# A change to a kernel

A Trainium2 kernel in raw Bass. Each change is traced through the code before it is run; then its result is given, and at the end why.

## The inputs

From the reference program:

~~~python
D_MODEL = 1024
BATCH = 1
SEQ = 1024
DEPTH = 1
DEC_BATCH = 8
DEC_SEQ = 1
PAST_LEN = 2048
PAGE_SIZE = 128
NSA_HEADS = 8
NSA_KV_HEADS = 2
NSA_GROUP = NSA_HEADS // NSA_KV_HEADS
HEAD_DIM = 64
ROPE_DIM = HEAD_DIM // 4
ROPE_THETA = 500000.0
CMP_BLOCK = 32
CMP_STRIDE = 16
SEL_BLOCK = 64
SEL_TOPN = 16
WINDOW = 512
Q_BLOCK = 128
FORCE_BONUS = 1000.0
N_NSA_ROWS = 4
DN_HEADS = 4
DN_HEAD_DIM = 128
DN_WIDTH = DN_HEADS * DN_HEAD_DIM
DN_CONV = 4
DN_CHUNK = 64
N_GROUPS = 4
EXPERTS_PER_GROUP = 8
N_EXPERTS = N_GROUPS * EXPERTS_PER_GROUP
TOP_K = 2
D_EXPERT = 512
MOE_BLOCK = 128
EPS = 1e-6
NSA_Q_COLS = NSA_HEADS * HEAD_DIM
NSA_KV_COLS = NSA_KV_HEADS * HEAD_DIM
SPLIT_SIZES = (NSA_Q_COLS,) + (NSA_KV_COLS,) * 6 + (NSA_HEADS * 3, 3 * DN_WIDTH, DN_HEADS, DN_HEADS, DN_WIDTH, D_MODEL, D_MODEL)
IN_COLS = sum(SPLIT_SIZES)
kernel_name = 'hybrid_nsa_gdn_hmoe_step'
~~~

The reference program's inputs, by name, type and shape:

~~~text
x_prompt: float32 [1, 1024, 1024]
x_sample: float32 [8, 1, 1024]
cache_nsa: float32 [1, 160, 128, 4, 2, 64]
page_table: int32 [8, 16]
state_win: float32 [1, 8, 512, 2, 2, 64]
state_dn_conv: float32 [1, 8, 3, 1536]
state_dn_S: float32 [1, 8, 4, 128, 128]
norm_mix: float32 [1, 1024]
w_in: float32 [1, 1024, 5408]
q_norm: float32 [1, 64]
k_norm: float32 [1, 3, 64]
cmp_pos: float32 [1, 2, 32, 64]
w_cmp: float32 [1, 2, 32, 64, 64]
dn_conv_w: float32 [1, 4, 1536]
dn_A_log: float32 [1, 4]
dn_dt_bias: float32 [1, 4]
dn_norm: float32 [1, 128]
w_proj_a: float32 [1, 512, 1024]
w_proj_b: float32 [1, 512, 1024]
w_out: float32 [1, 1024, 1024]
norm_ffn: float32 [1, 1024]
w_router_g: float32 [1, 1024, 4]
b_router_g: float32 [1, 4]
w_router_e: float32 [1, 1024, 32]
b_router_e: float32 [1, 32]
w_gate: float32 [1, 32, 1024, 512]
w_up: float32 [1, 32, 1024, 512]
w_down: float32 [1, 32, 512, 1024]
~~~

## The kernel

This version passes the check below. Parts that the changes do not touch are left out, as marked.

~~~python
from contextlib import ExitStack
import numpy as np
import concourse.bass as bass
from concourse import mybir
BF16 = mybir.dt.bfloat16
F32 = mybir.dt.float32
I32 = mybir.dt.int32
ALU = mybir.AluOpType
ACT = mybir.ActivationFunctionType
AX = mybir.AxisListType
P = 128
D = 1024
KD = D // P
TP = 1024
TS = 8
TT = TP + TS
NT = TP // P
# ... lines 18 to 21 left out
NH, NKV, HD = 8, 2, 64
# ... lines 23 to 25 left out
NE, NG, EPG = 32, 4, 8
# ... lines 27 to 29 left out
NCP = 63
NCS = 127
NSEL = 33
MAXBLK = 48
# ... lines 34 to 38 left out
def constants():
    cols, where, at = [], {}, 0
    def put(name, a):
        nonlocal at
        full = np.zeros((P, int(np.prod(a.shape[1:]))), np.float32)
        full[:a.shape[0]] = a.reshape(a.shape[0], -1)
        cols.append(full)
        where[name] = (at, full.shape[1])
        at += full.shape[1]
    i = np.arange(P)
# ... lines 49 to 54 stand in the diff
    put("lower", np.where(i[None, :] < i[:, None], -BIG, 0.0))
    b = np.arange(64)
    put("ident64", (i[:, None] % 64 == b[None, :]) * 1.0)
    for s in (1, 2, 4, 8, 16, 32):
        m = (b[:, None] // (2 * s) == b[None, :] // (2 * s)) & (b[:, None] // s % 2 == 1) & (b[None, :] // s % 2 == 0)
        put(f"level{s}", np.tile(m, (2, 1)) * 1.0)
    inv = (np.float32(500000.0) ** (-np.arange(ROT, dtype=np.float32) / np.float32(ROT))).astype(np.float32)
    def angles(pos):
        return (pos.astype(np.float32)[..., None] * inv).astype(np.float32)
    pos = np.concatenate([np.arange(TP).reshape(NT, P), np.full((1, P), PAST)]).T
    put("cos", np.cos(angles(pos)))
    put("sin", np.sin(angles(pos)))
    put("ccos", np.cos(angles(16 * i + 31)))
    put("csin", np.sin(angles(16 * i + 31)))
    put("causal", np.where(i[None, :] > i[:, None], -BIG, 0.0))
    put("edge", np.where(i[None, :] <= i[:, None], -BIG, 0.0))
    n = np.arange(64)
    put("cmpmask", np.where(16 * n[None, None, :] + 31 > np.arange(TP).reshape(NT, P).T[:, :, None], -BIG, 0.0))
    put("cmpvalid", (i[:, None] >= 31) * 1.0)
    n, s = np.arange(NCS), np.arange(NSEL)
    put("ovl", ((16 * n[:, None] <= 64 * s + 63) & (16 * n[:, None] + 31 >= 64 * s)) * 1.0)
    put("bonus", np.tile(np.where((s == 0) | (s == 32) | (s == 31), 1000.0, 0.0), (64, 1)))
    h = np.arange(64)
    put("group", (h[:, None] // 4 == h[None, :] // 4) * 1.0)
    put("seq", (h[:, None] // 8 == np.arange(8)[None, :]) * 1.0)
    put("eid", np.tile(np.arange(NE, dtype=np.float32), (P, 1)))
    put("blk", np.tile(128.0 * np.arange(NT + 1), (P, 1)))
    put("blkid", np.tile(1.0 * np.arange(MAXBLK), (P, 1)))
    put("tokvalid", (i[:, None] < TS) * 1.0)
    tok = np.arange(9 * P).reshape(9, P).T
    put("tok", np.stack([tok - TT] * 2, 2))
    return np.concatenate(cols, axis=1).astype(np.float32), where
# ... lines 87 to 107 left out
class Region:
    def __init__(self, L, start, end):
        self.L, self.start, self.end = L, start, end
    def __call__(self, name, shape, dt=F32):
        size = int(np.prod(shape[1:])) * (2 if dt == mybir.dt.bfloat16 else 4)
# ... lines 113 to 117 left out
A_HT = BASE
A_CONST = A_HT + KD * TT * 4
A_OB = A_CONST + ((CONST.shape[1] * 4 + 31) // 32) * 32
A_R = A_OB + DH * TT * 4
A_RS = A_R + NT * RW * 4
A_DN = A_RS + RW * 4
A_OA = A_DN + 12 * TT * 4
A_FREE = A_OA + DH * TT * 4
A_QT = A_DN
A_KT = A_QT + 4 * TT * 4
A_MID = A_KT + 4 * TT * 4
A_END = 229344
THIRDS = [(TT // 3 * i, TT // 3) for i in range(3)]
# ... lines 131 to 141 left out
def block_project(nc, L, PS, C, constants_in, table, x_p, x_s, norm_gain, w_in, hT, R, Rs, dnT, state_conv, conv_w, A_log, dt_bias, q_norm, k_norm, state_win, ab_p, ab_s,
# ... lines 143 to 146 left out
    with ctx:
        sem = L.signals.named("p_")
        w_loaded = [sem(f"w_loaded{i}") for i in range(2)]
        mm_done, act_copied = sem("mm"), sem("act_copied")
        rows_loaded, rows_tp, tail_tp, tail_copied, conv_done, silu_done, sq_done, sum_done, sum_copied, root_done, bcast_done, unit_done = map(
            sem, ("rows_loaded", "rows_tp", "tail_tp", "tail_copied", "conv", "silu", "sq", "sum", "sum_copied", "root", "bcast", "unit"))
# ... lines 153 to 158 stand in the diff
        x4, junk, xn, rms, rs, ng = (N(n, [P] + d) for n, d in (("x", [4, D]), ("junk", [D]), ("xn", [2, D]), ("rms", [16]), ("rs", [16]), ("norm_gain", [KD])))
        sizes = [P] * NT + [TS]
        HEAD = WHERE["ones"][0]
        w = [L.at("w0", A_OB, [P, KD, 512]), L.at("w1", A_OA, [P, KD, 512])]
        wv = w_in.rearrange("(k p) n -> p k n", p=P)
        F = Region(L, A_FREE, A_END - 512)
        acc = F("conv_acc", [P, 2, TT])
        rows = L.at("conv_rows", A_FREE, [NR, NC * P])
        rot = [L.at(f"q_rot{i}", A_FREE + 2048 * i, [P, NT, 8, ROT]) for i in range(4)]
        samp = F("conv_samp", [P, 2, 4, TS])
        rn = F("conv_rn", [P, 72])
        gain = F("q_gain", [P, 3, HD])
        ss, mean, r = (F("q_" + n, [P, NT + 1, 12]) for n in ("ss", "mean", "r"))
# ... lines 172 to 177 stand in the diff
        loads += [([(Z0, MA0)], RZ)]
        units, first = [], []
        for c, (pieces, at) in enumerate(loads):
# ... lines 181 to 187 stand in the diff
                        dst = dst.rearrange("p (j g d) -> p g j d", g=NKV, d=HD)
                    units.append((c, n, width, None, t, dst))
            else:
                for m in range(4):
# ... lines 192 to 197 stand in the diff
            counts.append(done[c % 2])
        DN = 3
        Z = 6
        silu_at = {}
        for c in range(NC):
            j, x = c // 4, c % 4
            silu_at[first[DN + j + 1] + (3 * x + 2 if j < 2 else x + 1)] = c
        sum_at = {i + 2: c for i, c in silu_at.items() if c < 8}
        norms = [(c, j, t0, n) for c in range(8) for j, (t0, n) in enumerate(((0, 512), (512, 512), (TP, TS)))]
        norm_at = {first[Z] + 3 + k: range(4 * k, 4 * k + 4) for k in range(6)}
        cases = [(c, P, R[:, c, :]) for c in range(NT)] + [(NT, TS, Rs[:, :])]
        spans = ((P, 0, NT), (TS, NT, NT + 1))
        heads = lambda x, at, n: x[:, at:at + n * HD].rearrange("p (h d) -> p h d", d=HD)
# ... lines 211 to 213 left out
        def _(sp):
# ... lines 215 to 233 left out
            sp.dma_start(table[:, HEAD:], constants_in[:, HEAD:]).then_inc(table_loaded, 16)
# ... lines 235 to 238 left out
            sp.dma_start(gain[:, 0, :], q_norm.unsqueeze(0).to_broadcast([P, HD])).then_inc(gain_loaded, 16)
            sp.dma_start(gain[:, 1, :], k_norm[0].unsqueeze(0).to_broadcast([P, HD])).then_inc(gain_loaded, 16)
            sp.dma_start(gain[:, 2, :], k_norm[1].unsqueeze(0).to_broadcast([P, HD])).then_inc(gain_loaded, 16)
# ... lines 242 to 250 left out
            sp.wait_ge(tail_copied, 3)
# ... lines 252 to 255 left out
        def _(pe):
            def rows_of_taps():
                pe.wait_ge(rows_loaded, 32)
                for c in range(NC):
                    ins = nc.tensor.transpose(PS[4][:, c * NR:(c + 1) * NR], rows[0:NR, c * P:(c + 1) * P], C["ident"][0:NR, 0:NR])
# ... lines 261 to 266 stand in the diff
                    ins = nc.tensor.transpose(PS[7][0:3 + TS, x * P:(x + 1) * P], dnT[:, 4 * j + x, TP - 3:TT], C["ident"])
                ins.then_inc(tail_tp, 1)
            def sums(c):
                pe.wait_ge(sq_done, c + 1)
                for t in range(NT + 1):
                    n = P if t < NT else TS
                    ins = nc.tensor.matmul(PS[4][0:n, 8 * t + c:8 * t + c + 1], acc[:, c % 2, t * P:t * P + n], C["ones"][:, 0:1], start=True, stop=True)
                ins.then_inc(sum_done, 1)
            def spread(u):
                c, j, t0, n = norms[u]
                if u == 0:
                    pe.wait_ge(root_done, 2)
                if u >= 2:
                    pe.wait_ge(unit_done, u - 1)
                out = PS[5 + u % 2]
                if j < 2:
                    for t in range(4):
                        k = 8 * (4 * j + t) + c
                        ins = nc.tensor.transpose(out[:, t * P:(t + 1) * P], rn[:, k:k + 1].to_broadcast([P, P]), C["ident"])
# ... lines 286 to 288 left out
            def turn(t):
                pe.wait_ge(xn_ready, t + 1)
                if t >= 2:
                    pe.wait_ge(ht_done, t - 1)
                n = sizes[t]
                for k in range(KD):
# ... lines 295 to 300 stand in the diff
            seen = -1
            for i, (c, m_rows, n, m, t, _) in enumerate(units):
                if c == 0:
                    pe.wait_ge(ht_done, t + 1)
                if c != seen:
                    pe.wait_ge(w_loaded[c % 2], counts[c])
                    seen = c
# ... lines 308 to 313 stand in the diff
                        lhsT, rhs = w[c % 2][:, k, m * P:(m + 1) * P], hT[:, k, t:t + n]
                    ins = nc.tensor.matmul(PS[i % 4][0:m_rows, 0:n], lhsT, rhs, start=(k == 0), stop=(k == KD - 1))
# ... lines 316 to 321 stand in the diff
                if i - 1 in first[DN + 1:]:
                    last_rows(first.index(i - 1) - DN - 1)
                if i in sum_at:
                    sums(sum_at[i])
# ... lines 326 to 329 left out
        def _(act):
            act.dma_start(ng[:, :], norm_gain.rearrange("(k p) -> p k", p=P), allow_slow_non_contiguous=True).then_inc(ng_loaded, 16)
            def decay_steps():
# ... lines 333 to 335 left out
                for i, (n, t, a, b, out) in enumerate(decays):
# ... lines 337 to 346 left out
                    act.wait_ge(squares_done, t)
                nc.scalar.activation(junk[0:n, :], x4[0:n, t % 4, :], ACT.Square, accum_out=rms[0:n, t:t + 1]).then_inc(squares_done, 1)
            for t in range(5):
                square(t)
# ... lines 351 to 359 stand in the diff
                    decay_steps()
                if i in silu_at:
                    x = silu_at[i]
                    act.wait_ge(tail_tp, x // 4 + 1)
# ... lines 364 to 366 left out
        def _(pool):
            pool.wait_ge(head_loaded, 16)
            for t, n in enumerate(sizes):
                pool.wait_ge(squares_done, t + 1)
                pool.tensor_scalar(rms[0:n, t:t + 1], rms[0:n, t:t + 1], 1.0 / D, EPS, ALU.mult, ALU.add).then_inc(msq_done, 1)
# ... lines 372 to 378 stand in the diff
                    ins = nc.gpsimd.tensor_tensor(sq[0:n, c % 2, slot:slot + h, :], heads(x, at, h), heads(x, at, h), ALU.mult)
                ins.then_inc(qsq_done, 1)
            pool.wait_ge(mean_done, 2)
            for n, a, b in spans:
                nc.gpsimd.tensor_tensor(r[0:n, a:b, :], mean[0:n, a:b, :], C["mhalf"][0:n, 0:1].unsqueeze(2).to_broadcast([n, b - a, 12]), ALU.pow).then_inc(r_done, 1)
            pool.wait_ge(gain_ready, 1)
            for c, n, x in cases:
                pool.wait_ge(x_done, c + 1)
                for i, (at, h, slot) in enumerate(GROUPS):
                    ins = nc.gpsimd.tensor_tensor(heads(x, at, h), heads(x, at, h), gain[0:n, i:i + 1, :].to_broadcast([n, h, HD]), ALU.mult)
# ... lines 389 to 396 left out
        def _(dve):
            step = Steps(dve, dve_step)
            def columns(t):
                n = sizes[t]
                dve.wait_ge(turned, t + 1)
                for j in range(2):
                    ins = nc.vector.tensor_tensor(
                        hT[:, 4 * j:4 * j + 4, t * P:t * P + n],
# ... lines 405 to 407 left out
            def normed_columns():
                dve.wait_ge(ng_loaded, 16)
                for t, n in enumerate(sizes):
# ... lines 411 to 413 left out
                    nc.vector.tensor_scalar(xn[0:n, t % 2, :], x4[0:n, t % 4, :], rs[0:n, t:t + 1], None, ALU.mult).then_inc(xn_ready, 1)
                    if t >= 1:
                        columns(t - 1)
                columns(NT)
# ... lines 418 to 423 stand in the diff
                    step(nc.vector.tensor_scalar(zz, yy, -1.0, None, ALU.mult))
                    step(nc.vector.tensor_tensor(zz, zz, yy, ALU.min))
                    dve.wait_ge(act_step, 2 * i + 3)
                    step(nc.vector.scalar_tensor_tensor(yy, yy, 0.0, zz, ALU.max, ALU.add))
                    step(nc.vector.tensor_tensor(yy, yy, par[0:n, 0:4].unsqueeze(1).to_broadcast([n, t, 4]), ALU.mult))
                    step(nc.vector.tensor_scalar(out[0:n, :, 0:4], yy, -1.0, None, ALU.mult))
            def normalise():
# ... lines 431 to 434 left out
                for n, a, b in spans:
                    nc.vector.tensor_scalar(mean[0:n, a:b, :], ss[0:n, a:b, :], 1.0 / HD, EPS, ALU.mult, ALU.add).then_inc(mean_done, 1)
                dve.wait_ge(r_done, 2)
                for c, n, x in cases:
                    for at, h, slot in GROUPS:
                        ins = nc.vector.tensor_tensor(heads(x, at, h), heads(x, at, h), r[0:n, c, slot:slot + h].unsqueeze(2).to_broadcast([n, h, HD]), ALU.mult)
                    ins.then_inc(x_done, 1)
            def rotate():
                dve.wait_ge(table_loaded, 16)
                dve.wait_ge(xg_done, NT + 1)
                for i, (at, h, slot) in enumerate(GROUPS):
                    for n, t0, t1, x in ((P, 0, NT, R[:, :, at:at + h * HD]), (TS, NT, NT + 1, Rs[:, at:at + h * HD].unsqueeze(1))):
                        x = x.rearrange("p t (h d) -> p t h d", d=HD)
# ... lines 448 to 459 left out
            def sampled(j):
                dve.wait_ge(act_copied, ends[DN + j])
                st = taps[:, 4 * j:4 * j + 4, 4:NR].rearrange("p c (b j) -> p c b j", j=3)
                tap = lambda k: taps[:, 4 * j:4 * j + 4, k:k + 1].to_broadcast([P, 4, TS])
                step(nc.vector.tensor_tensor(samp[:, 0], dnT[:, 4 * j:4 * j + 4, TP:TT], tap(3), ALU.mult))
# ... lines 465 to 467 left out
            def keep_rows(j):
                dve.wait_ge(tail_tp, j + 1)
                nc.vector.tensor_copy(tail[:, 512 * j:512 * j + 512], PS[7][0:3 + TS, :]).then_inc(tail_copied, 1)
            def convolve(c):
# ... lines 472 to 476 left out
                nc.vector.tensor_copy(a[:, TP:TT], samp[:, 0, c % 4, :])
# ... lines 478 to 494 left out
            nc.vector.tensor_scalar(gain[:, 0, :], gain[:, 0, :], HD ** -0.5, None, ALU.mult).then_inc(gain_ready, 1)
# ... lines 496 to 509 left out
            for u, (c, j, t0, n) in enumerate(norms):
# ... lines 511 to 513 left out
def block_delta(nc, L, PS, C, dnT, ab, S_out):
    ctx = ExitStack()
    with ctx:
        sem = L.signals.named("g_")
        gsum_done, gcol_ready, rows_tp, grow_done, kk_done, qk_done = map(sem, ("gsum", "gcol", "rows_tp", "grow", "kk", "qk"))
        w_done, w_copied, z_done, tu_done = ([sem(f"{n}{i}") for i in range(2)] for n in ("w", "w_copied", "z", "tu"))
        mask_done, first_mask, t_init, u_init, low_ready, diag_ready, zeroed, s_scaled, vb_ready = map(
            sem, ("mask", "first_mask", "t_init", "u_init", "low", "diag", "zeroed", "s_scaled", "vb"))
        x_done, x_copied, y_done, off_ready = ([sem(f"{n}{i}") for i in range(2)] for n in ("x", "x_copied", "y", "off"))
        first_tp, wT_done, wT_copied, vnew_done, vnew_copied, o_done, qs_scaled, s_done, s_ready = map(
            sem, ("first_tp", "wT", "wT_copied", "vnew", "vnew_copied", "o", "qs_scaled", "s", "s_ready"))
        sums_done, d_in, d_exp, a_ready, qkd_ready, kv_ready, o_ready, dve_step, col_done, s_stored, small_ready = map(
# ... lines 526 to 721 left out
        def _(dve):
# ... lines 723 to 747 left out
            def first(c):
# ... lines 749 to 778 left out
            first(0)
            for c in range(NT):
# ... lines 781 to 798 left out
                if c + 1 < NT:
                    first(c + 1)
            follow(NT - 1)
        @block.scalar
        def _(act):
# ... lines 804 to 817 left out
            def copy_wT(c):
                act.wait_ge(wT_done, c + 1)
                nc.scalar.copy(wT[:, :, :], v4(PS[3])).then_inc(wT_copied, 1)
            def copy_values(c):
                act.wait_ge(vnew_done, c + 1)
                nc.scalar.copy(vnew[:, :, :], v4(PS[0])).then_inc(vnew_copied, 1)
# ... lines 824 to 831 left out
            def copy_x(c):
                for half in range(2):
                    act.wait_ge(x_done[half], c + 1)
                    nc.scalar.copy(X[up, 2 * half:2 * half + 2, :], bank[half][up, 384:512].rearrange("p (h n) -> p h n", h=2)).then_inc(x_copied[half], 1)
            def diagonal(c):
                for half in range(2):
                    act.wait_ge(tu_done[half], NL * (c + 1))
                nc.scalar.copy(UF[c % 2][up, :, 0:64], TU[c % 2][up, 1])
                nc.scalar.copy(UF[c % 2][dn, :, 64:P], TU[c % 2][dn, 1]).then_inc(diag_ready, 1)
            exps(0, 0)
            exps(0, 1)
            for c in range(NT):
                for l in range(NL):
                    for half in range(2):
                        act.wait_ge(w_done[half], NL * c + l + 1)
                        nc.scalar.copy(Wb[:, 2 * half:2 * half + 2, :], bank[half][:, 0:128].rearrange("p (h n) -> p h n", h=2)).then_inc(w_copied[half], 1)
# ... lines 848 to 863 left out
def block_delta_sample(nc, L, PS, C, state_S, dnT, ab_s, Os, S_out):
    ctx = ExitStack()
    with ctx:
        sem = L.signals.named("e_")
        S_loaded = sem("S_loaded")
        S_stored = [sem("S_stored0"), sem("S_stored1")]
        row_done, row_ready, kS_done, v_ready, vb_done, T1_done, S_ready, o_done, o_copied, otp_done, dve_step = map(
# ... lines 871 to 881 left out
        q, k, v = (dnT[:, 4 * i:4 * i + 4, TP:TT] for i in range(3))
# ... lines 883 to 922 left out
        def _(act):
            act.wait_ge(row_done, 1)
            nc.scalar.activation(row[:, 0], PS[3][:, 0:32].rearrange("p (h b) -> p h b", h=DH), ACT.Exp).then_inc(row_ready, 1)
            nc.scalar.copy(row[:, 1], PS[3][:, 32:64].rearrange("p (h b) -> p h b", h=DH)).then_inc(row_ready, 1)
# ... lines 927 to 950 left out
def block_gate_compress(nc, L, PS, C, dnT, Os, R, Rs, dn_norm, obT, gates_p, gates_s, qT, kT, cmp_pos, w_cmp, cpos, kv_cmp):
    ctx = ExitStack()
    with ctx:
        sem = L.signals.named("h_")
        gain_loaded, silu_done, zg_done, sq_done, ss_done, mean_done, r_done, y_done, y_tp_done, ob_copied, dve_step = map(
            sem, ("gain", "silu", "zg", "sq", "ss", "mean", "r", "y", "y_tp", "ob_copied", "dve_step"))
        qk_tp_done, q_copied, k_copied = map(sem, ("qk_tp", "q_copied", "k_copied"))
        pos_loaded, pos_tp, pos_copied, w_loaded, half_done, x_copied, kv_done, c_done, c_copied, twin_ready = map(
# ... lines 959 to 980 left out
        def _(act):
            nc.scalar.activation(gates_p[:, :, :], R[:, :, NG0:RAB], ACT.Sigmoid)
            nc.scalar.activation(gates_s[:, :], Rs[:, NG0:RAB], ACT.Sigmoid)
            for c, n, x in cases:
                act.wait_ge(qk_tp_done, 2 * c + 1)
                nc.scalar.copy(qT[:, :, c * P:c * P + n], PS[2 * (c % 2)][:, :].rearrange("p (j n) -> p j n", j=4)[:, :, 0:n]).then_inc(q_copied, 1)
# ... lines 987 to 989 left out
            nc.scalar.copy(X[64:P, :, :, 0:NCP], halves[64:P, :, :, 1:NCP + 1]).then_inc(x_copied, 1)
            for c, n, o, z in tiles:
                act.wait_ge(y_tp_done, c + 1)
                nc.scalar.copy(obT[:, :, c * P:c * P + n], PS[c % 2][:, :].rearrange("p (h n) -> p h n", h=DH)[:, :, 0:n]).then_inc(ob_copied, 1)
        @block.gpsimd
        def _(pool):
# ... lines 996 to 1000 left out
            for i, (n, a, b) in enumerate(((P, 0, NT), (TS, NT, NT + 1))):
# ... lines 1002 to 1007 left out
        def _(dve):
# ... lines 1009 to 1031 left out
            for a in range(2):
                for i in range(2):
                    put = cpos[:, i, :].rearrange("p (g e) -> p g e", g=2)
                    part = PS[6 + a][:, 64 * i:64 * i + 64].unsqueeze(1).to_broadcast([P, 2, 64])
                    ins = nc.vector.tensor_copy(put, part) if a == 0 else nc.vector.tensor_tensor(put, put, part, ALU.add)
# ... lines 1037 to 1042 left out
        def _(pe):
            for c, n, x in cases:
# ... lines 1045 to 1051 left out
                for j, at in enumerate((KS0, KW0, KC0, VC0)):
# ... lines 1053 to 1099 left out
def block_cmp_norm(nc, L, PS, C, k_gain, n, B, kc, kcT, base, end, bank=0, values=None):
    ctx = ExitStack()
    with ctx:
        sem = L.signals.named(f"r{B}_")
        loaded, mean_done, r_done, k_ready, tp_done, copied, dve_step = map(sem, ("loaded", "mean", "r", "k_ready", "tp", "copied", "dve_step"))
        T = Region(L, base, end)
        gain = T("r_gain", [P, HD])
        sq = T("r_sq", [P, 2 * B, HD])
        mean, r = T("r_mean", [P, 2 * B]), T("r_r", [P, 2 * B])
        rot = [T(f"r_rot{i}", [P, 2 * B, ROT]) for i in range(4)]
        x = kc.rearrange("p b (g d) -> p (b g) d", d=HD)
        block = ctx.enter_context(nc.Block())
        @block.sync
        def _(sp):
            sp.dma_start(gain[:, :], k_gain.unsqueeze(0).to_broadcast([P, HD])).then_inc(loaded, 16)
# ... lines 1115 to 1125 left out
        def _(dve):
# ... lines 1127 to 1129 left out
            nc.vector.tensor_scalar(mean[0:n, :], mean[0:n, :], 1.0 / HD, EPS, ALU.mult, ALU.add).then_inc(mean_done, 1)
            dve.wait_ge(r_done, 1)
            dve.wait_ge(loaded, 16)
            step(nc.vector.tensor_tensor(x, x, r[0:n, :].unsqueeze(2).to_broadcast([n, 2 * B, HD]), ALU.mult))
            step(nc.vector.tensor_tensor(x, x, gain[0:n, :].unsqueeze(1).to_broadcast([n, 2 * B, HD]), ALU.mult))
# ... lines 1135 to 1153 left out
def block_attend_prompt(nc, L, PS, C, qT, kT, kcT, kv_cmp, R, gates, oaT):
# ... lines 1155 to 1157 left out
    with ctx:
        sem = L.signals.named("a_")
        masks_ready, spread_ready, s_done, max_done, exp_done, sc_ready, tp_done, act_pt, dve_pt, pv_done, fin_done, o_done, dve_step, pool_step = map(
            sem, ("masks", "spread", "s", "max", "exp", "sc", "tp", "act_pt", "dve_pt", "pv", "fin", "o", "dve_step", "pool_step"))
        T = Region(L, A_MID - 2 * TT * 4, A_OA)
# ... lines 1163 to 1173 left out
        units = [(i, j) for i in reversed(range(NT)) for j in range(4)]
        NU = len(units)
        def window(i):
            return max(0, i - NWT)
        def pieces(i):
            segments = []
            for branch, first in ((1, 0), (2, window(i))):
                segments.append([[(branch, a, k, min(4, i + 1 - k), 0)] for a, k in enumerate(range(first, i + 1, 4))])
# ... lines 1182 to 1187 left out
        def width(part):
# ... lines 1189 to 1200 left out
        for u, (i, j) in enumerate(units):
            for k in range(2):
                for n, q in enumerate(quads(i)[k]):
                    stream.append((u, k, n, q))
        first_of = {}
        for f, (u, k, n, q) in enumerate(stream):
# ... lines 1207 to 1210 left out
        last_of_unit = {u: max(f for f, s in enumerate(stream) if s[0] == u) for u in range(NU)}
        piece_base = [0]
        for i, j in units:
            piece_base.append(piece_base[-1] + sum(len(s) for s in pieces(i)))
        in_segment = lambda u, k: [f for f, s in enumerate(stream) if s[0] == u and s[1] == k]
        block = ctx.enter_context(nc.Block())
        @block.tensor
        def _(pe):
            def score(u, k):
                i, j = units[u]
                seg = pieces(i)
                n = piece_base[u] + k * len(seg[0])
                for piece in seg[k]:
# ... lines 1224 to 1226 left out
                    for part in piece:
                        branch, a, k0, tiles, col = part
                        w = width(part)
# ... lines 1230 to 1241 left out
                        for g in range(2):
                            for m, (c, cols, mask) in enumerate(masks):
# ... lines 1244 to 1246 left out
            def turn(f):
                u, k, n, quad = stream[f]
                i, j = units[u]
# ... lines 1250 to 1256 left out
                else:
                    pe.wait_ge(exp_done, piece_base[u] + len(pieces(i)[0]) if k == 0 else piece_base[u + 1])
                    for x, (branch, g, at, keys, kt) in enumerate(quad):
                        ins = nc.tensor.transpose(bank[0:keys, x * P:(x + 1) * P], Pb[u % 2][:, g, at:at + keys], C["ident"])
                ins.then_inc(tp_done, 1)
            def weigh(f):
# ... lines 1263 to 1265 left out
                i, j = units[u]
# ... lines 1267 to 1269 left out
                for x, (branch, g, at, keys, kt) in enumerate(quad):
                    if branch == 0:
                        v, first, last = kv_cmp[0:NCP, 1, 64 * g:64 * g + 64], True, True
                    else:
                        c = (VS0, VW0)[branch - 1] + 64 * g
                        v, first, last = R[:, kt, c:c + 64], kt == (0, window(i))[branch - 1], kt == i
                    ins = nc.tensor.matmul(PS[6 + u % 2][64 * g:64 * g + 64, branch * P:(branch + 1) * P], v,
                                           PT[real[f] % RING][0:keys, x * P:(x + 1) * P], start=first, stop=last)
# ... lines 1278 to 1281 left out
            for u in range(NU):
                for k in range(2):
                    for n, f in enumerate(in_segment(u, k)):
# ... lines 1285 to 1290 left out
        def copy_quad(engine, f):
# ... lines 1292 to 1295 left out
            put = nc.scalar.copy if on_act[f] else nc.vector.tensor_copy
            if quad is None:
                if u >= 2:
                    engine.wait_ge(fin_done, u - 1)
                put(Bt[u % 2], src[:, 0:3 * P]).then_inc(done, 1)
# ... lines 1301 to 1304 left out
            for rows, a, b in ((P, 0, full), (NCP, full, len(quad))):
                if b > a:
                    ins = put(PT[real[f] % RING][0:rows, a * P:b * P], src[0:rows, a * P:b * P])
            ins.then_inc(done, 1)
        @block.vector
        def _(dve):
            step = Steps(dve, dve_step)
            def maxima(u, k):
                i, j = units[u]
# ... lines 1314 to 1316 left out
                for piece in seg[k]:
                    dve.wait_ge(s_done, n + 1)
                    for part in piece:
                        branch, a, k0, tiles, col = part
                        c = stat(branch, a)
                        ins = nc.vector.tensor_reduce(stats[:, c:c + 2], S[n % 2][:, :, col:col + width(part)], AX.X, ALU.max, negate=True)
# ... lines 1323 to 1329 left out
            def scales(u):
                i, j = units[u]
# ... lines 1332 to 1365 left out
        def _(pool):
# ... lines 1367 to 1371 left out
            for copy, whole in ((ident16, C["ident"]), (causal16, C["causal"]), (edge16, C["edge"]), (cmpmask16, C["cmpmask"])):
                nc.gpsimd.tensor_copy(copy[:, :], whole).then_inc(masks_ready, 1)
            widen(0)
            for u, (i, j) in enumerate(units):
# ... lines 1376 to 1383 left out
        def _(act):
            def exps(u, k):
                i, j = units[u]
# ... lines 1387 to 1392 left out
                for piece in seg[k]:
# ... lines 1394 to 1397 left out
                    for part in piece:
                        branch, a, k0, tiles, col = part
                        c0, c, w, o = stat(branch, 0), stat(branch, a), width(part), at(i, branch, k0)
# ... lines 1401 to 1420 left out
class Values:
    def __init__(self, nc, L, cache, pages):
        self.cache, self.pages = cache, pages
        self.loaded = [nc.alloc_semaphore(f"value_loaded{i}") for i in range(2)]
# ... lines 1425 to 1427 left out
        self.stage = [L.at(f"v_stage{i}", A_DN + 12288 * i, [P, n, P]) for i, n in enumerate((14, 24, 24))]
# ... lines 1429 to 1431 left out
        self.home = {first + i: tile[:, i, :] for tile, first in homes for i in range(tile.shape[1])}
    def load(self, queue, loaded, first, end):
        for n in range(first, end):
            page = queue.value_load(self.pages[0:1, n:n + 1], min_val=0, max_val=self.cache.shape[0] - 1)
            queue.dma_start(self.home[n], self.cache[bass.ds(page, 1), :, 3 * P:4 * P].rearrange("a t c -> (a t) c")).then_inc(loaded[n // 64], 16)
def block_window_keys(nc, L, PS, C, state_win, page_table, qT, kT, gates_s, qbd, snew, g64, pages, sw, cache, stage, key_loaded):
    ctx = ExitStack()
    with ctx:
        sem = L.signals.named("w_")
        zeroed, qbd_ready, loaded, pages_loaded, other_loaded, tp_done, act_copied, dve_copied, own_done, s_done, new_done = map(
            sem, ("zeroed", "qbd", "loaded", "pages_loaded", "other_loaded", "tp", "act_copied", "dve_copied", "own", "s", "new"))
# ... lines 1443 to 1465 left out
        def _(pe):
# ... lines 1467 to 1471 left out
            for b in range(TS):
                if b >= 4:
                    pe.wait_ge((act_copied, dve_copied)[b % 2], (b - 4) // 2 + 1)
# ... lines 1475 to 1477 left out
            for b in range(TS):
                pe.wait_ge((act_copied, dve_copied)[b % 2], b // 2 + 1)
# ... lines 1480 to 1482 left out
        def _(act):
            for b in range(0, TS, 2):
                act.wait_ge(tp_done, b + 1)
                nc.scalar.copy(kwT[:, b, :], PS[b % 4]).then_inc(act_copied, 1)
# ... lines 1487 to 1496 left out
def block_cache_keys(nc, L, PS, C, cache, pages, w_cmp, cpos, qbd, kcs, vcs, stage, key_loaded, values):
    ctx = ExitStack()
    with ctx:
        sem = L.signals.named("k_")
        twin_ready, w_loaded, tp_done, act_copied, dve_copied, half_done, x_act, x_dve, s_done, kv_done, c_copied = map(
            sem, ("twin", "w_loaded", "tp", "act_copied", "dve_copied", "half", "x_act", "x_dve", "s", "kv", "c_copied"))
# ... lines 1503 to 1512 left out
        def copies(engine, parity, done):
            def copy(b, n):
                half, q = n // 6, n % 6
                engine.wait_ge(tp_done, QS * b + n + 1)
                src = PS[4 + n % 2]
                put = nc.scalar.copy if parity == 0 else nc.vector.tensor_copy
                at = 1024 * half + 512 * (q % 2)
                if b >= 2:
                    engine.wait_ge(half_done if q < 4 else s_done, b - 1)
                if q < 4:
                    s = src.rearrange("p (h q t) -> p t q h", q=8, t=2)
                    for g in range(2):
                        for t in range(2):
                            ins = put(T2[b % 2][64 * t:64 * t + 64, q // 2, g, :, at // 16:at // 16 + 32], s[64 * g:64 * g + 64, t])
                else:
                    ins = put(T3[b % 2][:, at:at + 512], src)
                ins.then_inc(done, 1)
            def halves(b):
# ... lines 1531 to 1534 left out
                if parity == 0:
                    nc.scalar.copy(X[64:P, :, 0:NCS], v[64:P, :, 1:NCS + 1]).then_inc(x_act, 1)
# ... lines 1537 to 1542 left out
            for b in range(TS + 1):
                for n in range(parity, QS, 2):
                    if b < TS:
                        copy(b, n)
# ... lines 1547 to 1551 left out
        def _(act):
            load_pair_weights(nc, act, w_cmp, W, w_loaded)
            copies(act, 0, act_copied)
# ... lines 1555 to 1573 left out
        def _(pe):
            def turn(b, n):
# ... lines 1576 to 1580 left out
                if m >= 2:
                    pe.wait_ge((act_copied, dve_copied)[m % 2], (m - 2) // 2 + 1)
# ... lines 1583 to 1585 left out
            def compress(b, c):
                i, g = c // 2, c % 2
                if c == 0:
                    pe.wait_ge(act_copied, QS // 2 * (b + 1))
# ... lines 1590 to 1614 left out
            for b in range(TS + 1):
                for n in range(QS):
                    if b < TS:
                        turn(b, n)
                    if b >= 1:
                        if n < 4:
                            compress(b - 1, n)
                        elif n < 8:
                            scores(b - 1, n - 4)
                        elif n == 8:
# ... lines 1625 to 1629 left out
def load_gate_weights(queue, w_in, q, wg, g_loaded):
    wv = w_in.rearrange("(k p) n -> p k n", p=P)
    for i, at in enumerate((MA0, MB0)):
        queue.dma_start(wg[q % 3][:, :, i, :], wv[:, :, at + 256 * q:at + 256 * q + 256]).then_inc(g_loaded[q % 3], 16)
def block_attend_sample(nc, L, PS, C, values, state_win, kcsT, vcs, qbd, snew, g64, sw, Rs, oaT, w_in, wg, g_loaded, w_a, wa, wa_loaded):
    ctx = ExitStack()
    with ctx:
        sem = L.signals.named("b_")
        vw_loaded = sem("vw_loaded")
        c_done, grouped, g_copied, imp_done, ct_done, ct_copied, pd_done, pd_copied, pt_done, act_pt, dve_pt, o_done = map(
            sem, ("c", "grouped", "g_copied", "imp", "ct", "ct_copied", "pd", "pd_copied", "pt", "act_pt", "dve_pt", "o"))
        max_done, exp_done, p_ready, pg_ready, dve_step, pd_ready, o_copied, otp_done = map(
# ... lines 1642 to 1654 left out
        def _(sp):
# ... lines 1656 to 1661 left out
            for g in range(2):
                sp.dma_start(wa[64 * g:64 * g + 64, :, :], w_a[256 * g:256 * g + 256].rearrange("(j d) n -> d j n", d=HD)).then_inc(wa_loaded, 16)
# ... lines 1664 to 1668 left out
        def _(pe):
# ... lines 1670 to 1693 left out
            for half in range(2):
# ... lines 1695 to 1699 left out
                for i, at in enumerate((VS0, VW0)):
# ... lines 1701 to 1716 left out
        def _(act):
# ... lines 1718 to 1720 left out
            nc.scalar.copy(pgT[0:NCS, :], PS[5][0:NCS, 0:64]).then_inc(g_copied, 1)
            act.wait_ge(ct_done, 1)
            nc.scalar.copy(pcT[0:NCS, :], PS[7][0:NCS, 0:64]).then_inc(ct_copied, 1)
# ... lines 1724 to 1728 left out
            nc.scalar.copy(PT[:, 0:8, :], PS[4][:, :].rearrange("p (t r) -> p t r", r=64)).then_inc(act_pt, 1)
        @block.vector
        def _(dve):
# ... lines 1732 to 1772 left out
            for g in range(2):
                nc.vector.tensor_copy(oaT[64 * g:64 * g + 64, :, TP:TT], o[64 * g:64 * g + 64, 4 * g:4 * g + 4, :])
def block_merge(nc, L, PS, C, w_in, w_b, w_out, hT, oaT, obT, mixed, wg, g_loaded, wa, wa_loaded, wo, wo_loaded):
    ctx = ExitStack()
    with ctx:
        sem = L.signals.named("x_")
        wb_loaded, mm_done, sig_done, t_done, m_done = map(sem, ("wb_loaded", "mm", "sig", "t", "m"))
# ... lines 1780 to 1782 left out
        units = [(m, t0, n) for m in range(KD) for t0, n in THIRDS]
# ... lines 1784 to 1795 left out
        def _(pe):
            for u, (m, t0, n) in enumerate(units):
# ... lines 1798 to 1803 left out
                for i in range(2):
                    for k in range(KD):
                        ins = nc.tensor.matmul(PS[b + i][:, 0:n], wg[q % 3][:, k, i, c:c + P], hT[:, k, t0:t0 + n], start=(k == 0), stop=(k == KD - 1))
                for i, (w, o, loaded, count) in enumerate(((wa, oaT, wa_loaded, 32), (wb, obT, wb_loaded, 16))):
# ... lines 1808 to 1813 left out
        def _(act):
            for u, (m, t0, n) in enumerate(units):
# ... lines 1816 to 1821 left out
        def _(dve):
            for u, (m, t0, n) in enumerate(units):
# ... lines 1824 to 1827 left out
        def _(pool):
            for u, (m, t0, n) in enumerate(units):
                pool.wait_ge(t_done, 2 * u + 2)
                nc.gpsimd.tensor_tensor(mixed[m][:, t0:t0 + n], sg[u % 2][:, 0, 0:n], sg[u % 2][:, 1, 0:n], ALU.add).then_inc(m_done, 1)
def block_out(nc, L, PS, C, x_p, x_s, norm_ffn, w_rg, w_re, b_rg, b_re, mixed, wo, wo_loaded, h2_rows, logits, y_p, y_s):
    ctx = ExitStack()
    with ctx:
        sem = L.signals.named("o_")
        small_loaded, scaled, zeroed, zero_stored, mm_done, x1_done, sq_done, mean_done, r_done, xn_done, h2_done, tp_done, x1T_done, lg_done, lg_copied, summed = map(
# ... lines 1837 to 1860 left out
        def _(sp):
# ... lines 1862 to 1879 left out
            sp.dma_start(h2_rows[TT:TT + 1, :], zrow[:, :]).then_inc(zero_stored, 16)
# ... lines 1881 to 1938 left out
        def _(act):
            for t, n in tiles:
# ... lines 1941 to 1948 left out
                for half in range(2):
                    ins = nc.scalar.copy(x1T[:, t % 2, 4 * half:4 * half + 4, 0:n], PS[4 + half][:, :].rearrange("p (k n) -> p k n", k=4)[:, :, 0:n])
# ... lines 1951 to 1963 left out
def expert_weights(L, w_gate, w_up, w_down):
    sem = L.signals.named("f_")
# ... lines 1966 to 1970 left out
    def load_gate_and_up(queue, par, e):
        for dst, w in ((wg[par], w_gate), (wu[par], w_up)):
            queue.dma_start(dst, source(w, e)).then_inc(gu_loaded[par], 16)
# ... lines 1974 to 1976 left out
def block_route(nc, L, PS, C, logits, weight, tokens, slot_weight, blocks, weights):
# ... lines 1978 to 1980 left out
    with ctx:
        sem = L.signals.named("t_")
        step_sem, exp_in, exp_done, a_ready, rank_done, iota_done, iota_ready, hot_ready, table_done = map(
# ... lines 1984 to 1994 left out
        before = Y("t_before", [P, NT1 + 1, NE])
# ... lines 1996 to 2008 left out
        def _(dve):
# ... lines 2010 to 2018 left out
            V.memset(tokens[:, MAXBLK:MAXBLK + 2, 0], TT)
# ... lines 2020 to 2076 left out
            for i in range(PARTS):
# ... lines 2078 to 2080 left out
                for c, x in enumerate((C["tok"], weight[:, :, :].rearrange("p t k -> p (t k)"))):
# ... lines 2082 to 2088 left out
            V.tensor_scalar(tokens[:, 0:MAXBLK, 0], PS[3][:, 0:MAXBLK], float(TT), None, ALU.add)
# ... lines 2090 to 2097 left out
        def _(act):
            act.wait_ge(iota_done, 1)
            nc.scalar.copy(iota[:, :], PS[2][:, 0:P]).then_inc(iota_ready, 1)
# ... lines 2101 to 2118 left out
def block_experts(nc, L, PS, C, weights, h2_rows, tokens, slot_weight, blocks, y_p, y_s):
    ctx = ExitStack()
    with ctx:
        sem = L.signals.named("f_")
# ... lines 2123 to 2137 left out
        def each_block(engine, first=None, tail=None, rest=None):
            nothing = lambda *a: None
            first, tail, rest = first or nothing, tail or nothing, rest or nothing
            n = engine.value_load(blocks[0:1, MAXBLK:MAXBLK + 1], min_val=NE, max_val=MAXBLK)
            first(0, 1, 1, 0)
            rest(0, 1, 1)
            def step(b, par, i):
                first(par, i + 1 if par else i + 2, i + 2, b)
# ... lines 2146 to 2153 left out
            with engine.If(n > NE):
                with engine.Fori(NE // 2, MAXBLK // 2) as i:
                    for par, b, number in ((0, 2 * i, i + 1), (1, 2 * i + 1, i + 1)):
                        with engine.If(b < n):
                            first(par, number, i + 1 + par, b)
# ... lines 2159 to 2184 left out
        def _(pool):
# ... lines 2186 to 2197 left out
            def scatter(par, u):
# ... lines 2199 to 2207 left out
                for c, y in enumerate((y_p, y_s)):
# ... lines 2209 to 2250 left out
        def _(act):
            def copy_rows(par, u):
                act.wait_ge(tp_done[par], u + 1)
                nc.scalar.copy(xT[par][:, 0:4, :], PS[0][:, :].rearrange("p (k n) -> p k n", k=4)).then_inc(xT_act[par], 1)
# ... lines 2255 to 2284 left out
def build(nc, I, O):
    L = Layout(nc)
    whole = nc.alloc_psum_tensor("psum", [P, 4096], F32)
    PS = [whole[:, 512 * i:512 * i + 512] for i in range(8)] + [whole[:, :]]
    table = L.at("constants", A_CONST, [P, CONST.shape[1]])
    C = {name: table[:, a:a + n] for name, (a, n) in WHERE.items()}
    hT = L.at("hT", A_HT, [P, KD, TT])
    R = L.at("R", A_R, [P, NT, RW])
# ... lines 2293 to 2359 left out
    ins = {n: nc.dram_tensor(n, a.shape, mybir.dt.from_np(a.dtype), kind="ExternalInput").ap() for n, a in arrays.items()}
# ... lines 2361 to 2364 left out
~~~

## The check

Each version is built for the chip and then run in the instruction-level simulator with its race detector on. The run must end, and the outputs must be finite and agree with the reference within bounds. A version can fail by a data race, a semaphore race, a deadlock, NaN or inf, wrong values, a read of memory that it has not written, or a refusal by the build. The simulator fills memory that was never written with NaN and refuses most reads of bytes that still belong to an earlier tile.

## Change 1, to the kernel above

~~~diff
--- before.py
+++ after.py
@@ -49,6 +49,7 @@
     put("ident", np.eye(P))
     put("mhalf", np.full((P, 16), -0.5))
     put("ones", np.ones((P, P)))
+    put("fold", (i[:, None] % 32 == 24 + np.arange(TS)[None, :]) * 1.0)
     put("tri", (i[:, None] <= i[None, :]) * 1.0)
     put("strictT", (i[:, None] < i[None, :]) * 1.0)
     put("upper", np.where(i[None, :] >= i[:, None], BIG, 0.0))
@@ -153,6 +154,7 @@
         par_loaded, gain_loaded, act_step, dve_step, qsq_done, qss_done, mean_done, r_done, gain_ready, x_done, xg_done, rope_done, stored = map(
             sem, ("par_loaded", "gain_loaded", "act_step", "dve_step", "qsq", "qss", "mean", "r", "gain", "x", "xg", "rope", "stored"))
         x_loaded = [sem(f"x_loaded{i}") for i in range(4)]
+        folded, fold_copied = map(sem, ("folded", "fold_copied"))
         head_loaded, table_loaded, ng_loaded, squares_done, msq_done, rs_ready, xn_ready, turned, ht_done = map(
             sem, ("head_loaded", "table_loaded", "ng_loaded", "squares", "msq", "rs", "xn", "turned", "ht"))
         N = Region(L, A_DN, A_OA)
@@ -172,6 +174,7 @@
         par, y, z = F("decay_par", [P, 8]), F("decay_y", [P, NT, 4]), F("decay_z", [P, NT, 4])
         taps = F("conv_taps", [P, NC, NR])
         sq = F("q_sq", [P, 2, 12, HD])
+        parts = F("sample_parts", [P, 512])
         tail = L.at("conv_tail", A_RS, [P, NC * P])[32:43, :]
         loads = [([(1024, QKV0), (AB0, Z0)], 1024), ([(0, 512)], 0), ([(512, 1024)], 512)]
         loads += [([(QKV0 + 512 * j, QKV0 + 512 * j + 512)], None) for j in range(3)]
@@ -181,7 +184,7 @@
             width = sum(b - a for a, b in pieces)
             first.append(len(units))
             if at is not None:
-                for t in range(NT + 1):
+                for t in (range(NT + 1) if c < 6 else (NT, *range(NT))):
                     n = P if t < NT else TS
                     dst = R[:, t, at:at + width] if t < NT else Rs[0:TS, at:at + width]
                     if at == 0:
@@ -192,6 +195,7 @@
                     for t0, n in THIRDS:
                         units.append((c, P, n, m, t0, dnT[:, 4 * (c - 3) + m, t0:t0 + n]))
         ends = first[1:] + [len(units)]
+        sample_units = [i for i, unit in enumerate(units) if unit[1] == TS]
         counts, done = [], [0, 0]
         for c, (pieces, _) in enumerate(loads):
             done[c % 2] += 16 * len(pieces)
@@ -261,6 +265,7 @@
                 ins.then_inc(rows_tp, 1)
             def last_rows(j):
                 pe.wait_ge(act_copied, ends[DN + j])
+                pe.wait_ge(fold_copied, 3)
                 if j:
                     pe.wait_ge(tail_copied, j)
                 for x in range(4):
@@ -295,6 +300,16 @@
                     ins = nc.tensor.transpose(PS[4 + 2 * (t % 2) + k // 4][:, (k % 4) * P:(k % 4) * P + n],
                                               xn[0:n, t % 2, k * P:(k + 1) * P], C["ident"][0:n, 0:n])
                 ins.then_inc(turned, 1)
+            def fold(x):
+                width = units[sample_units[x]][2]
+                if x == 0:
+                    pe.wait_ge(table_loaded, 16)
+                pe.wait_ge(act_copied, sample_units[x] + 1)
+                if x:
+                    pe.wait_ge(fold_copied, x)
+                if x == 3:
+                    pe.wait_ge(tail_copied, 3)
+                nc.tensor.matmul(PS[7][0:TS, 0:width], C["fold"], parts[:, 0:width], start=True, stop=True).then_inc(folded, 1)
             pe.wait_ge(head_loaded, 16)
             turn(0)
             turn(1)
@@ -308,6 +323,10 @@
                 if i >= 4:
                     pe.wait_ge(act_copied, i - 3)
                 for k in range(KD):
+                    if m_rows == TS:
+                        q = 32 * (k % 4)
+                        ins = nc.tensor.matmul(PS[i % 4][q:q + 32, 0:n], hT[:, k, TT - 32:TT], w[c % 2][:, k, 0:n], start=(k < 4), stop=(k >= 4))
+                        continue
                     if m is None:
                         lhsT, rhs = hT[:, k, t * P:t * P + m_rows], w[c % 2][:, k, 0:n]
                     else:
@@ -316,6 +335,8 @@
                 ins.then_inc(mm_done, 1)
                 if i < NT - 1:
                     turn(i + 2)
+                if i - 1 in sample_units:
+                    fold(sample_units.index(i - 1))
                 if i == NT + 1:
                     pe.wait_ge(table_loaded, 16)
                     rows_of_taps()
@@ -351,9 +372,21 @@
             for i, (c, m_rows, n, m, t, dst) in enumerate(units):
                 act.wait_ge(mm_done, i + 1)
                 s = PS[i % 4][0:m_rows, 0:n]
-                if c == 1:
+                if i in sample_units:
+                    s, dst = PS[i % 4][:, 0:n], parts[:, 0:n]
+                    if sample_units.index(i):
+                        act.wait_ge(folded, sample_units.index(i))
+                elif c == 1:
                     s = s.rearrange("p (g j d) -> p g j d", g=NKV, d=HD)
                 nc.scalar.copy(dst, s).then_inc(act_copied, 1)
+                if i - 1 in sample_units:
+                    x = sample_units.index(i - 1)
+                    _, _, width, _, _, out = units[i - 1]
+                    act.wait_ge(folded, x + 1)
+                    s = PS[7][0:TS, 0:width]
+                    if x == 1:
+                        s = s.rearrange("p (g j d) -> p g j d", g=NKV, d=HD)
+                    nc.scalar.copy(out, s).then_inc(fold_copied, 1)
                 if i + 5 <= NT:
                     square(i + 5)
                 if i == ends[0] + 1:
@@ -372,7 +405,10 @@
                 pool.wait_ge(msq_done, t + 1)
                 pool.tensor_tensor(rs[0:n, t:t + 1], rms[0:n, t:t + 1], C["mhalf"][0:n, 0:1], ALU.pow).then_inc(rs_ready, 1)
             for c, n, x in cases:
-                pool.wait_ge(act_copied, first[2] + c + 1)
+                if c < NT:
+                    pool.wait_ge(act_copied, first[2] + c + 1)
+                else:
+                    pool.wait_ge(fold_copied, 3)
                 if c >= 2:
                     pool.wait_ge(qss_done, c - 1)
                 for at, h, slot in GROUPS:
@@ -418,6 +454,7 @@
             def decay_steps():
                 dve.wait_ge(par_loaded, 32)
                 dve.wait_ge(act_copied, ends[0])
+                dve.wait_ge(fold_copied, 1)
                 for i, (n, t, a, b, out) in enumerate(decays):
                     yy, zz = y[0:n, 0:t], z[0:n, 0:t]
                     step(nc.vector.tensor_tensor(yy, a, par[0:n, 4:8].unsqueeze(1).to_broadcast([n, t, 4]), ALU.add))
~~~

### Trace

1. The diff, hunk by hunk.
   - Constants: `fold`, 8 columns, placed after `ones`. It moves `A_OB` and every address computed from it.
   - Semaphores `folded` and `fold_copied`.
   - Buffer `parts`, [P, 512] F32, in region F.
   - Unit order: for c = 6 the sample unit comes first.
   - `sample_units`, the list of units with 8 rows.
   - `last_rows` gains a wait for `fold_copied` 3.
   - New PE helper `fold(x)`, writing PS[7][0:8].
   - Sample matmuls go to four 32-partition strips of PS[i % 4].
   - The PE loop calls `fold` one unit after a sample unit.
   - ACT copies the sample bank to `parts`, then PS[7] to `Rs` one unit later.
   - Pool case 8 and DVE `decay_steps` wait on `fold_copied`.

2. Unit numbering. `loads` has c = 0, 1, 2 with a column target, c = 3 to 5 for QKV, and c = 6 for Z. Counts are 9, 9, 9, 12, 12, 12, 9. So `first` = [0, 9, 18, 27, 39, 51, 63] and there are 72 units. Sample units are 8, 17 and 26. For c = 6, `(NT, *range(NT))` puts it at 63. `sample_units` = [8, 17, 26, 63].

3. Space for the constants and `parts`. The printed `put` calls sum to 2407 columns before and 2415 after: 9628 bytes rounds to 9632, and 9660 to 9664, a shift of 32 bytes. F holds 8256 + 256 + 288 + 768 + 1344 + 32 + 128 + 128 + 1344 + 6144 = 18688 bytes if NC = 12, NR = 28, plus 2048 = 20736. Taking RW = 1824 from the column counts, `A_FREE` is BASE + 33024 + 9664 + 16512 + 58368 + 7296 + 49536 + 16512 = BASE + 190912. The limit `A_END - 512` is 228832, leaving 37920 - BASE. BASE is in a left-out line; at 16384 the room is 21536 bytes and the sum fits by 800. The total remains conditional on that unseen value, so no fault is shown here.

4. Is the sample arithmetic right? The stationary slice `hT[:, k, TT - 32:TT]` is tokens 1000 to 1031, so the eight samples are rows 24 to 31. K = 128, M = 32, and output starts are q = 0, 32, 64, 96, all legal column tiles. k = 0 to 3 start one group per quadrant and k = 4 to 7 add to the same quadrants. By the Trainium skill's page on PSUM, a starting matmul clears its bank only on the quadrants it writes, so the four open groups are independent. Every one of the 128 rows is written. `C["fold"]` picks p % 32 == 24 + t and sums four strips into row t. The values come out as the full K sum.

5. Are the 24 prompt columns in that slice ready? Unit 8 has c = 0 and waits for `ht_done` 9, which covers `columns(7)` and `columns(8)`. Later units follow on PE. The question ends at `pe.wait_ge(ht_done, t + 1)`.

6. Is `fold` loaded? HEAD is the start of `ones`, so `fold` arrives with `table[:, HEAD:]`. `fold(0)` waits `table_loaded` 16 before its matmul. That covers it.

7. First trip, x = 0. PE issues unit 9, increments `mm_done` to 10, then `fold(0)` waits `act_copied` 9, which ACT gives after unit 8. The matmul gives `folded` 1. ACT copies unit 9, waits `folded` 1, reads PS[7][0:8] and gives `fold_copied` 1. Neither side needs the other's later instruction. PS[7] was last used by `turn(7)`; unit 8's wait for `ht_done` 9 shows it consumed.

8. Middle trip, x = 1. ACT waits `folded` 1 before writing `parts` for unit 17, so the overwrite follows fold 0's read. PE at i = 18 waits `act_copied` 18 and `fold_copied` 1, then writes PS[7]. ACT at i = 18 rearranges into the g, j order that unit 17's `dst` has. x = 2 at i = 27 is alike, giving `fold_copied` 3. All are increments by one engine in order.

9. Readers of `Rs`. `decay_steps` waits `fold_copied` 1, covering the a and b columns of c = 0. Pool case 8 waits `fold_copied` 3, which covers Q and K columns. Both follow the moved writer. The SP stores are in left-out lines and nothing is claimed about them.

10. `last_rows` triggers when `i - 1 in first[DN + 1:]`, that is first[4:] = [39, 51, 63]. So `last_rows(0)` is at i = 40, `last_rows(1)` at 52 and `last_rows(2)` at 64. Its new wait for `fold_copied` 3 was met by ACT at i = 27, and keeps PS[7] from being overwritten before the third copy. Sound for j = 0 and 1.

11. Last trip, x = 3. It fires when i - 1 = 63, so also at i = 64. Which comes first in the PE loop? The printed order after `ins.then_inc(mm_done, 1)` is `turn`, then `if i - 1 in sample_units: fold(...)`, then the `rows_of_taps` test, then `if i - 1 in first[DN + 1:]: last_rows(...)`. At i = 64, `fold(3)` is issued ahead of `last_rows(2)`.

12. What does `fold(3)` wait for? `if x == 3: pe.wait_ge(tail_copied, 3)`. The increments of `tail_copied` are in DVE's `keep_rows(j)`, one per j, after `dve.wait_ge(tail_tp, j + 1)`. The third needs `tail_tp` 3. `tail_tp` is raised at the end of `last_rows(j)`, one per j, so its third increment is in `last_rows(2)`, which sits behind the blocked wait on PE's own queue. By then only `last_rows(0)` and `last_rows(1)` have run, so `tail_tp` is 2 and `tail_copied` can reach at most 2.

13. Can anything else release it? ACT at i = 64 copies unit 64 and waits `folded` 4, which is `fold(3)` itself. The printed SP line only waits for `tail_copied` 3. PE waits on DVE, and DVE on a later PE instruction: a closed cycle on any timing.

14. Weighing. The cycle PE `tail_copied` 3, DVE `tail_tp` 3, PE `last_rows(2)` is certain on every schedule. The earlier folds, the parts reuse, the PSUM groups and the bank hand-offs are ordered. Space depends on the unseen BASE and is a lesser risk of a refusal. The forecast is that the run stops with PE stuck at unit 64.

Verdict before the run: it deadlocks (chance of passing: 2 in 100).

### Result

The version deadlocked.

~~~text
DeadlockException: Deadlock detected!
simulate(): machine quiescent with 13 timeline(s) still parked — deadlock:
  Core 0: DVE waits for PE, PE waits for DVE.
  The program has branches, so an instruction said to be still to come may never run.
  Core 0: DVE is stuck at I-1796 (TensorCopy, kernel.py:507): p_tail_tp (Sem106) is 2 and must be >= 3. PE I-937 (Matmult, kernel.py:272) would add 1, but comes 5 instructions after I-930, where PE is stuck.
  Core 0: PE is stuck at I-930 (Matmult, kernel.py:312): p_tail_copied (Sem107) is 2 and must be >= 3. DVE I-1796 (TensorCopy, kernel.py:507) would add 1, but DVE is stuck at it.
  Core 0: PL is stuck at I-1480 (TensorTensor, kernel.py:430): p_sum_copied (Sem112) is 0 and must be >= 2. DVE I-1808 (TensorScalarPtr, kernel.py:525) would add 1, but comes 7 instructions after I-1796, where DVE is stuck; 1 more instruction would add to it.
  Core 0: ACT is stuck at I-1314 (TensorCopy, kernel.py:389): p_folded (Sem133) is 3 and must be >= 4. PE I-930 (Matmult, kernel.py:312) would add
~~~

## Trying a fix

Step 12 found it: PE at I-930, the `fold(3)` matmul, wants `p_tail_copied` 3; DVE at I-1796 wants `p_tail_tp` 3; PE's I-937 in `last_rows(2)` lies 5 instructions later. The repair tried here issues `last_rows(2)` before `fold(3)`, keeping the wait that protects PS[7].

~~~diff
--- before.py
+++ after.py
@@ -336,4 +336,6 @@
                 if i < NT - 1:
                     turn(i + 2)
+                if i - 1 in first[DN + 1:]:
+                    last_rows(first.index(i - 1) - DN - 1)
                 if i - 1 in sample_units:
                     fold(sample_units.index(i - 1))
@@ -341,6 +343,4 @@
                     pe.wait_ge(table_loaded, 16)
                     rows_of_taps()
-                if i - 1 in first[DN + 1:]:
-                    last_rows(first.index(i - 1) - DN - 1)
                 if i in sum_at:
                     sums(sum_at[i])
~~~

At i = 64 `last_rows(2)` needs only `act_copied` 63, `fold_copied` 3 and `tail_copied` 2, all reached. DVE then gives `tail_copied` 3, `fold(3)` runs and ACT gets `folded` 4. Only unit 64 runs both helpers, so other issue orders stay. No address or count changes. The remaining risk is a left-out reader of the Z columns of `Rs` that counts `act_copied` alone, or one that relied on the old unit order. Chance of passing: 82 in 100.

The patched version passed the check.

The run confirms the order of issue at i = 64: the cycle is gone and the outputs agree. The patched version was not run on a chip. It cures the fault and keeps the whole change.

## Why change 1 failed

The deciding rule comes from the code: an engine's own queue is in order, so a wait must not stand ahead of the only instruction that can lead to its release. The kernel before the change had no fold, and `last_rows(2)` waited only for `act_copied` 63 and `tail_copied` 2, which earlier instructions supply. The same semaphore cycle would hang a chip (not run).

The trace in hindsight. The forecast was right, and by the true cause: steps 11 and 12 decided the case, and they hold. Step 3 rested on the left-out value of BASE, and on NC, NR and RW inferred; its doubt about space is settled, since the failing version built and ran, and the patched version keeps `parts`. Step 9 left the SP stores of `Rs` open, as their lines are left out; the pass of the patched version shows no fault there in the simulator.

To carry over. When a helper with a new wait is inserted in an engine's loop, follow the awaited count back to its source, and check at the exact trip that the source is not issued later on the same engine, even within the same iteration.
